# A change to a kernel

A Trainium2 kernel in Tile for eight cores. Each change is traced through the code before it is run; then its result is given, and at the end why.

## The inputs

From the reference program:

~~~python
D_MODEL = 1024
BATCH = 1
SEQ = 512
DEPTH = 2
N_META = 16
EPS = 1e-6
A_HEADS = 4
A_WIDTH = D_MODEL
A_HEAD_DIM = A_WIDTH // A_HEADS
A_CHUNK = 64
B_WIDTH = D_MODEL
B_BLOCKS = 8
B_BLOCK_DIM = B_WIDTH // B_BLOCKS
B_CONV = 4
LRU_C = 8.0
C_HEADS = D_MODEL // 128
C_QK_DIM = D_MODEL // (2 * C_HEADS)
C_V_DIM = 2 * C_QK_DIM
ROT_DIM = C_QK_DIM // 4
ROPE_THETA = 500000.0
Q_BLOCK = 128
D_FF = 4 * D_MODEL
N_AB = (DEPTH + 1) // 2
N_C = DEPTH // 2
AB_SPLITS = [A_WIDTH, A_WIDTH, A_WIDTH, A_WIDTH, A_HEADS, A_HEADS, B_WIDTH, B_WIDTH]
AB_IN = sum(AB_SPLITS)
C_SPLITS = [C_HEADS * 2 * C_QK_DIM, C_HEADS * 2 * C_QK_DIM, C_HEADS * C_V_DIM]
C_IN = sum(C_SPLITS)
kernel_name = "hybrid_mlstm_rglru_diffattn_trunk"
~~~

The reference program's inputs, by name, type and shape, before any split over the cores:

~~~text
x: bfloat16 [1, 512, 1024]
meta_tokens: bfloat16 [16, 1024]
norm_mix: bfloat16 [2, 1024]
norm_mlp: bfloat16 [2, 1024]
norm_final: bfloat16 [1024]
ab_w_in: bfloat16 [1, 1024, 6152]
ab_if_bias: bfloat16 [1, 8]
mlstm_norm: bfloat16 [1, 1024]
lru_conv_w: bfloat16 [1, 4, 1024]
lru_conv_b: bfloat16 [1, 1024]
lru_w_r: bfloat16 [1, 8, 128, 128]
lru_b_r: bfloat16 [1, 1024]
lru_w_i: bfloat16 [1, 8, 128, 128]
lru_b_i: bfloat16 [1, 1024]
lru_lambda: bfloat16 [1, 1024]
ab_w_out: bfloat16 [1, 2048, 1024]
c_w_in: bfloat16 [1, 1024, 3072]
c_lambda: bfloat16 [1, 4, 64]
c_subln: bfloat16 [1, 128]
c_w_out: bfloat16 [1, 1024, 1024]
mlp_w1: bfloat16 [2, 1024, 4096]
mlp_w2: bfloat16 [2, 4096, 1024]
~~~

## The kernel

This version passes the check below.

~~~python
import contextlib
import math
import ml_dtypes
import numpy as np
import concourse.bass as bass
from concourse import mybir
G8 = [list(range(8))]
BF = mybir.dt.bfloat16
F32 = mybir.dt.float32
ACT = mybir.ActivationFunctionType
ALU = mybir.AluOpType
AX = mybir.AxisListType
T = 528
NM = 16
HT = 264
QW = 272
HS = (256, 272)
CS = (256, 128, 144)
CO = (0, 256, 384)
SEQ = 512
D = 1024
KT = 8
EPS = 1e-6
LAM_INIT = 0.8 - 0.6 * math.exp(-0.3 * 1)
NEG = -1e30
C8 = ("core_a", "core_b", "hbm")
C4 = ("core_a", "core_b")
def input_shard_spec():
    return {
        "norm_mlp": (None, C8),
        "norm_final": (C8,),
        "mlstm_norm": (None, C4),
        "lru_conv_w": (None, None, C8),
        "lru_conv_b": (None, C8),
        "lru_w_r": (None, C8, None, None),
        "lru_b_r": (None, C8),
        "lru_w_i": (None, C8, None, None),
        "lru_b_i": (None, C8),
        "lru_lambda": (None, C8),
        "ab_w_out": (None, None, C8),
        "c_w_out": (None, None, C8),
        "mlp_w1": (None, None, C8),
        "mlp_w2": (None, C8, None),
    }
def _tables():
    bf = ml_dtypes.bfloat16
    ident = np.eye(128, dtype=np.float32)
    cap = np.zeros((2, 128, 5, QW), np.float32)
    for p in range(2):
        for i in range(5):
            s = 128 * i + np.arange(128)[:, None]
            t = 256 * p + np.arange(QW)[None, :]
            cap[p, :, i, :] = np.where(s <= t, 0.0, NEG)
    j = np.arange(128)
    caus = np.where(np.arange(144)[None, :] <= j[:, None] + 16, 0.0, NEG)
    caut = caus[:, 0:128].T
    tri = np.where(np.arange(16)[:, None] <= np.arange(16)[None, :], 0.0, NEG)
    inv = np.power(np.float32(500000.0), -np.arange(0, 16, 2, dtype=np.float32) / np.float32(16)).astype(np.float32)
    ang = np.arange(T, dtype=np.float32)[None, :] * inv[:, None]
    cos = np.ones((128, T), np.float32)
    sin = np.zeros((128, T), np.float32)
    rot = np.zeros((128, 128), np.float32)
    for c in range(2):
        for i in range(8):
            a, b = 64 * c + i, 64 * c + 8 + i
            cos[a] = cos[b] = np.cos(ang[i])
            sin[a] = sin[b] = np.sin(ang[i])
            rot[b, a] = -1.0
            rot[a, b] = 1.0
    return {
        "ident": ident.astype(bf),
        "cap": cap.astype(bf),
        "caus": np.concatenate([caus, caut], axis=1).astype(bf),
        "tri": tri.astype(bf),
        "cos": cos,
        "sin": sin,
        "rot": rot.astype(bf),
    }
def kernel(tc, ins, outs):
    nc = tc.nc
    out = outs[0]
    tb = {k: nc.inline_tensor(v, name="tbl_" + k) for k, v in _tables().items()}
    V, S, PE, GP, SP = nc.vector, nc.scalar, nc.tensor, nc.gpsimd, nc.sync
    pid = nc.partition_id()
    head = pid // 2
    par = pid % 2
    with contextlib.ExitStack() as stk:
        wp = stk.enter_context(tc.sbuf_pool(name="w", bufs=1))
        hp_ = stk.enter_context(tc.sbuf_pool(name="h", bufs=1))
        mix = contextlib.ExitStack()
        ap = mix.enter_context(tc.sbuf_pool(name="a0", bufs=1))
        rp = mix.enter_context(tc.sbuf_pool(name="r0", bufs=2))
        def W(shape, name, dt=BF):
            return wp.tile(shape, dt, name=name)
        def A(shape, name, dt=F32, tag=None):
            return ap.tile(shape, dt, name=name, tag=tag or name)
        def Hh(n, name, tag=None):
            return [hp_.tile([128, m], F32, name=f"{name}{p}", tag=f"{tag or name}{p}") for p, m in enumerate(n)]
        S.preload_act_table_set("natural_log_exp_and_others")
        x = ins["x"]
        win = ins["ab_w_in"]
        def load_cols(name, off, n, src=win):
            t = W([128, KT, n], name)
            SP.dma_start(out=t[:], in_=src[0, :, bass.ds(off, n)].rearrange("(k p) c -> p k c", p=128))
            return t
        xr = [A([128, D], f"xr{i}", BF) for i in range(5)]
        SP.dma_start(out=xr[0][0:NM, :], in_=ins["meta_tokens"][:, :])
        SP.dma_start(out=xr[0][NM:128, :], in_=x[0, 0:112, :])
        ident = W([128, 128], "ident")
        SP.dma_start(out=ident[:], in_=tb["ident"][:, :])
        for i in range(1, 4):
            SP.dma_start(out=xr[i][:], in_=x[0, 128 * i - 16:128 * i + 112, :])
        SP.dma_start(out=xr[4][0:16, :], in_=x[0, 496:512, :])
        prow = W([14, 128], "prow")
        grow = W([8, 128], "grow")
        S.dma_start(out=grow[:], in_=ins["norm_mix"][0, :].rearrange("(k p) -> k p", p=128))
        ifb = W([128, 8], "ifb")
        GP.dma_start(out=ifb[:], in_=ins["ab_if_bias"][0:1, :].partition_broadcast(128).squeeze(1))
        GP.dma_start(out=prow[0:4, :], in_=ins["lru_conv_w"][0, :, :])
        for r_, src in ((4, ins["lru_conv_b"][0:1, :]), (5, ins["lru_b_r"][0:1, :]), (6, ins["lru_b_i"][0:1, :]),
                        (7, ins["lru_lambda"][0:1, :])):
            GP.dma_start(out=prow[r_:r_ + 1, :], in_=src)
        GP.dma_start(out=prow[8:10, :], in_=ins["mlstm_norm"][0, :].rearrange("(k p) -> k p", p=128))
        GP.dma_start(out=prow[10:12, :], in_=ins["norm_mlp"][:, :])
        GP.dma_start(out=prow[12:13, :], in_=ins["norm_mix"][1:2, bass.ds(pid * 128, 128)])
        GP.dma_start(out=prow[13:14, :], in_=ins["c_subln"][0:1, :])
        gfb = W([128, 128], "gfb")
        GP.dma_start(out=gfb[:], in_=ins["norm_final"][:].unsqueeze(0).partition_broadcast(128).squeeze(1))
        lvb = W([128, 256], "lvb")
        GP.dma_start(out=lvb[:], in_=ins["c_lambda"][0:1].rearrange("o a b -> o (a b)").partition_broadcast(128).squeeze(1))
        wg = load_cols("wg", 4096, 8)
        wxb = load_cols("wxb", 4104 + pid * 128, 128)
        wgt = load_cols("wgt", 5128 + pid * 128, 128)
        wo = load_cols("wo", 3072 + head * 256, 256)
        wk = load_cols("wk", 1024 + head * 256, 256)
        wr = W([128, 128], "wr")
        SP.dma_start(out=wr[:], in_=ins["lru_w_r"][0, 0, :, :])
        wi = W([128, 128], "wi")
        SP.dma_start(out=wi[:], in_=ins["lru_w_i"][0, 0, :, :])
        cap = W([128, 5, QW], "cap")
        SP.dma_start(out=cap[:], in_=tb["cap"][bass.ds(par, 1), :, :, :].rearrange("o p i t -> p (o i) t"))
        wq = load_cols("wq", head * 256, 256)
        wv = load_cols("wv", 2048 + head * 256, 256)
        wout = W([128, 16, 128], "wout")
        SP.dma_start(out=wout[:, 0:8, :], in_=ins["ab_w_out"][0, 0:1024, :].rearrange("(k p) c -> p k c", p=128))
        SP.dma_start(out=wout[:, 8:16, :], in_=ins["ab_w_out"][0, 1024:2048, :].rearrange("(k p) c -> p k c", p=128))
        xs = A([128, 5, 128], "xs", BF)
        SP.dma_start(out=xs[0:NM, 0, :], in_=ins["meta_tokens"][:, bass.ds(pid * 128, 128)])
        SP.dma_start(out=xs[NM:128, 0, :], in_=x[0, 0:112, bass.ds(pid * 128, 128)])
        SP.dma_start(out=xs[:, 1:4, :], in_=x[0, 112:496, bass.ds(pid * 128, 128)].rearrange("(i p) c -> p i c", p=128))
        SP.dma_start(out=xs[0:16, 4, :], in_=x[0, 496:512, bass.ds(pid * 128, 128)])
        w1, w2 = [], []
        def load_mlp(l):
            a = W([128, KT, 512], f"w1_{l}")
            if l:
                V.memset(a[:, 0:8:4, 0:1], 0.0)
            SP.dma_start(out=a[:, 0:4, :], in_=ins["mlp_w1"][l, 0:512, :].rearrange("(k p) c -> p k c", p=128))
            SP.dma_start(out=a[:, 4:8, :], in_=ins["mlp_w1"][l, 512:1024, :].rearrange("(k p) c -> p k c", p=128))
            b = W([128, 4, D], f"w2_{l}")
            if l:
                V.memset(b[:, 0:4:2, 0:1], 0.0)
            SP.dma_start(out=b[:, 0:2, :], in_=ins["mlp_w2"][l, 0:256, :].rearrange("(k p) c -> p k c", p=128))
            SP.dma_start(out=b[:, 2:4, :], in_=ins["mlp_w2"][l, 256:512, :].rearrange("(k p) c -> p k c", p=128))
            w1.append(a)
            w2.append(b)
        load_mlp(0)
        wcq = load_cols("wcq", pid * 128, 128, ins["c_w_in"])
        wck = load_cols("wck", 1024 + pid * 128, 128, ins["c_w_in"])
        wcv = load_cols("wcv", 2048 + pid * 128, 128, ins["c_w_in"])
        cosb = W([128, T], "cosb", F32)
        SP.dma_start(out=cosb[:], in_=tb["cos"][:, :])
        sinb = W([128, T], "sinb", F32)
        SP.dma_start(out=sinb[:], in_=tb["sin"][:, :])
        rot = W([128, 128], "rot")
        SP.dma_start(out=rot[:], in_=tb["rot"][:, :])
        caus = W([128, 272], "caus")
        SP.dma_start(out=caus[:], in_=tb["caus"][:, :])
        tri = W([16, 16], "tri")
        SP.dma_start(out=tri[:], in_=tb["tri"][:, :])
        wco = W([128, 8, 128], "wco")
        SP.dma_start(out=wco[:], in_=ins["c_w_out"][0].rearrange("(k p) c -> p k c", p=128))
        ones = W([128, 128], "ones")
        V.memset(ones[:], 1.0)
        ones8 = W([8, 128], "ones8", F32)
        V.memset(ones8[:], 1.0 / D)
        onesv = W([128, 128], "onesv")
        V.memset(onesv[:], 1.0 / 128)
        ones_d = W([128, 1], "ones_d")
        V.memset(ones_d[:], 1.0 / D)
        epsc = W([128, 1], "epsc", F32)
        V.memset(epsc[:], EPS)
        def mm(ps, pairs):
            n = len(pairs)
            for i, (l, r) in enumerate(pairs):
                PE.matmul(ps, lhsT=l, rhs=r, start=(i == 0), stop=(i == n - 1))
        def rpow(o, i, e=-0.5):
            S.activation(o, i, ACT.Ln, bias=epsc[0:o.shape[0], :])
            S.activation(o, o, ACT.Exp, scale=e)
        mps = contextlib.ExitStack()
        psum = mps.enter_context(tc.psum_pool(name="ps0", bufs=4))
        def P2():
            return psum.tile([128, 2, 512], F32, name="ps")
        def both(w_):
            ps = P2()
            for p in range(2):
                mm(ps[:, p, 0:HT], [(w_(k), hnT[:, k, HT * p:HT * p + HT]) for k in range(KT)])
            return ps
        def own(w_):
            ps = P2()
            for c in range(2):
                mm(ps[:, c, 0:QW], [(w_[:, k, 128 * c:128 * c + 128], hnq[:, k, :]) for k in range(KT)])
            return ps
        def h2v(t):
            return t.rearrange("p (a b) -> p a b", a=2)
        c0 = math.sqrt(2.0 / math.pi)
        KN = [128, 128, 128, 128, 16]
        ET = mybir.EngineType
        CW, CB, BR, BI, LM, MN, NM0, NM1, NX1, SUB = 0, 4, 5, 6, 7, 8, 10, 11, 12, 13
        l0 = contextlib.ExitStack()
        l0.enter_context(tc.manual_schedule(engines={ET.PE, ET.Activation, ET.DVE}))
        wsrc = A([128, 512], "wsrc", BF)
        V.memset(wsrc[:], 1.0)
        wps = P2()
        def warm0(n):
            for _ in range(n):
                PE.matmul(wps[:, 0, :], lhsT=ones[:], rhs=wsrc[:], start=True, stop=True)
        gT = A([128, KT, 1], "gT", BF)
        hnT = A([128, KT, T], "hnT", BF)
        hnq = A([128, KT, QW], "hnq", BF)
        xbp = A([128, T + 3], "xbp", BF)
        V.memset(xbp[:, 0:3], 0.0)
        warm0(3)
        pp = psum.tile([128, 2, 1024], BF, name="ps")
        PE.transpose(pp[:, 0, 0:8], grow[:, :], ident[0:8, 0:8])
        V.tensor_copy(gT[:, :, 0], pp[:, 0, 0:8])
        gTf = A([128, KT], "gTf")
        V.tensor_copy(gTf[:], pp[:, 0, 0:8])
        sts, hrs, tps = {}, {}, {}
        def rows(i):
            n = KN[i]
            junk = rp.tile([128, D], BF, name="junk")
            sts[i] = rp.tile([128, 2], F32, name="st", bufs=5)
            if i == 2:
                V.scalar_tensor_tensor(out=junk[0:n, :], in0=xr[i][0:n, :], scalar=1.0 / D, in1=xr[i][0:n, :], op0=ALU.mult, op1=ALU.mult,
                                       accum_out=sts[i][0:n, 0:1])
            else:
                S.activation(junk[0:n, :], xr[i][0:n, :], ACT.Square, scale=1.0 / 32, accum_out=sts[i][0:n, 0:1])
            rpow(sts[i][0:n, 1:2], sts[i][0:n, 0:1])
        def turn_rows(i):
            n = KN[i]
            hr = rp.tile([128, D], BF, name="hr")
            V.tensor_scalar_mul(hr[0:n, :], xr[i][0:n, :], sts[i][0:n, 1:2])
            tps[i] = psum.tile([128, KT, 256], BF, name="ps")
            for k in range(KT):
                PE.transpose(tps[i][:, k, 0:n], hr[0:n, 128 * k:128 * k + 128], ident[0:n, 0:n])
        def put_rows(i):
            n = KN[i]
            m = 4 if i == 3 else KT
            V.tensor_mul(hnT[:, 0:m, 128 * i:128 * i + n], tps[i][:, 0:m, 0:n], gT[:, 0:m].to_broadcast([128, m, n]))
            for k in range(m, KT):
                S.activation(hnT[:, k, 128 * i:128 * i + n], tps[i][:, k, 0:n], ACT.Copy, scale=gTf[:, k:k + 1])
        wgr = W([128, KT, 2, 64], "wgr")
        ibf = W([128, 1], "ibf", F32)
        for g in range(2):
            GP.tensor_copy(wgr[:, :, g, :], wg[:, :, bass.ds(head + 4 * g, 1)].to_broadcast([128, KT, 64]))
        rows(0)
        rows(1)
        turn_rows(0)
        warm0(2)
        for i in range(2, 5):
            rows(i)
        turn_rows(1)
        put_rows(0)
        warm0(1)
        turn_rows(2)
        put_rows(1)
        warm0(1)
        turn_rows(3)
        put_rows(2)
        gps = P2()
        def gates(p):
            mm(gps[:, p, 0:HT], [(wgr[:, k, :, :].rearrange("p a b -> p (a b)"), hnT[:, k, HT * p:HT * p + HT]) for k in range(KT)])
        turn_rows(4)
        put_rows(3)
        put_rows(4)
        gates(0)
        gates(1)
        pf = W([128, 14], "pf", F32)
        pp = psum.tile([128, 2, 1024], BF, name="ps")
        PE.transpose(pp[:, 0, 0:14], prow[:, :], ident[0:14, 0:14])
        for g in range(2):
            GP.tensor_copy(ibf[64 * g:64 * g + 64, :], ifb[64 * g:64 * g + 64, bass.ds(head + 4 * g, 1)])
        V.tensor_copy(hnq[:], hnT[:, :, bass.ds(par * 256, QW)])
        V.tensor_copy(pf[:], pp[:, 0, 0:14])
        xps = both(lambda k: wxb[:, k, :])
        F = A([128, T], "F")
        Gt = A([128, T], "Gt")
        M = A([128, T], "M")
        zmin = A([128, T], "zmin")
        lnv = A([128, T], "lnv")
        lo, hi = slice(0, 64), slice(64, 128)
        S.activation(h2v(lnv[hi, :]), gps[hi, :, 0:HT], ACT.Abs, bias=ibf[hi, :])
        S.activation(lnv[hi, :], lnv[hi, :], ACT.Exp, scale=-1.0)
        S.activation(lnv[hi, :], lnv[hi, :], ACT.Ln, bias=1.0)
        S.copy(h2v(xbp[:, 3:3 + T]), xps[:, :, 0:HT])
        V.tensor_scalar(out=h2v(zmin[hi, :]), in0=gps[hi, :, 0:HT], scalar1=ibf[hi, :], scalar2=0.0, op0=ALU.add, op1=ALU.min)
        diag = W([128, 4, 128], "diag")
        for jj in range(4):
            V.tensor_scalar_mul(diag[:, jj, :], ident[:], pf[:, CW + jj:CW + jj + 1])
        V.tensor_tensor_scan(F[hi, :], zmin[hi, :], lnv[hi, :], 0.0, ALU.add, ALU.subtract)
        for r_ in (lo, hi):
            V.scalar_tensor_tensor(out=h2v(Gt[r_, :]), in0=gps[lo, :, 0:HT], scalar=ibf[lo, :], in1=h2v(F[hi, :]), op0=ALU.add, op1=ALU.subtract)
        nbg = W([128, 2], "nbg", F32)
        V.tensor_scalar_mul(nbg[:], pf[:, BR:BI + 1], 0.5)
        sp_t = W([128, 4], "sp_t", F32)
        S.activation(sp_t[:, 0:1], pf[:, LM:LM + 1], ACT.Abs)
        S.activation(sp_t[:, 1:2], sp_t[:, 0:1], ACT.Exp, scale=-1.0)
        S.activation(sp_t[:, 2:3], sp_t[:, 1:2], ACT.Ln, bias=1.0)
        V.tensor_scalar(out=sp_t[:, 3:4], in0=pf[:, LM:LM + 1], scalar1=-1.0, scalar2=0.0, op0=ALU.mult, op1=ALU.max)
        sp4 = W([128, 2], "sp4", F32)
        V.tensor_add(sp4[:, 0:1], sp_t[:, 2:3], sp_t[:, 3:4])
        V.tensor_scalar_mul(sp4[:, 1:2], sp4[:, 0:1], -4.0)
        V.tensor_scalar_mul(sp4[:, 0:1], sp4[:, 0:1], 4.0)
        gx = A([128, T], "gx")
        gg = A([128, T], "gg")
        gtp = both(lambda k: wgt[:, k, :])
        S.activation(h2v(gg[:]), gtp[:, :, 0:HT], ACT.Square)
        S.copy(h2v(gx[:]), gtp[:, :, 0:HT])
        S.preload_act_table_set("exp_and_others")
        cps = P2()
        for p in range(2):
            mm(cps[:, p, 0:HT], [(diag[:, jj, :], xbp[:, jj + HT * p:jj + HT * p + HT]) for jj in range(4)])
        xc = A([128, T], "xc")
        xcb = A([128, T], "xcb", BF)
        V.tensor_scalar_add(h2v(xcb[:]), cps[:, :, 0:HT], pf[:, CB:CB + 1])
        tho = A([128, 2, QW], "tho")
        ops = own(wo)
        S.activation(tho[:], ops[:, :, 0:QW], ACT.Tanh, scale=0.5)
        V.tensor_scalar(out=gg[:], in0=gg[:], scalar1=0.044715 * c0, scalar2=c0, op0=ALU.mult, op1=ALU.add)
        V.tensor_mul(gg[:], gg[:], gx[:])
        V.tensor_scalar_add(h2v(xc[:]), cps[:, :, 0:HT], pf[:, CB:CB + 1])
        V.tensor_tensor_scan(M[:], Gt[:], Gt[:], 0.0, ALU.max, ALU.max)
        qsl = bass.ds(par * 256, QW)
        nmq = A([128, QW], "nmq")
        V.tensor_scalar_mul(nmq[:], M[:, qsl], -1.0)
        rps, ips = P2(), P2()
        for ps, w_ in ((rps, wr), (ips, wi)):
            for p in range(2):
                PE.matmul(ps[:, p, 0:HT], lhsT=w_[:], rhs=xcb[:, HT * p:HT * p + HT], start=True, stop=True)
        Ti = A([128, T], "Ti")
        Tr = A([128, T], "Tr")
        T2 = A([128, T], "T2")
        ga = A([128, T], "ga")
        a2 = A([128, T], "a2")
        kT = A([128, 2, T], "kT", BF)
        qT = A([128, 2, QW], "qT", BF)
        vv = A([128, 5, 256], "vv", BF)
        S.activation(h2v(Tr[:]), rps[:, :, 0:HT], ACT.Tanh, scale=0.5, bias=nbg[:, 0:1])
        S.activation(h2v(Ti[:]), ips[:, :, 0:HT], ACT.Tanh, scale=0.5, bias=nbg[:, 1:2])
        S.activation(ga[:], Tr[:], ACT.Exp, scale=sp4[:, 1:2], bias=sp4[:, 1:2])
        S.activation(T2[:], Tr[:], ACT.Tanh, scale=sp4[:, 0:1], bias=sp4[:, 0:1])
        S.activation(a2[:], ga[:], ACT.Square)
        S.activation(gg[:], gg[:], ACT.Tanh)
        S.preload_act_table_set("natural_log_exp_and_others")
        kps = [both(lambda k, c=c: wk[:, k, 128 * c:128 * c + 128]) for c in range(2)]
        gcol = A([128, 5], "gcol")
        ar = A([128, 5, QW], "ar")
        em = A([128, QW], "em")
        def decay(i):
            n = KN[i]
            V.scalar_tensor_tensor(out=ar[0:n, i, :], in0=nmq[0:n, :], scalar=gcol[0:n, i:i + 1], in1=cap[0:n, i, :], op0=ALU.add, op1=ALU.min)
        for i in range(5):
            n = KN[i]
            jk = rp.tile([128, 128], F32, name="jk")
            V.scalar_tensor_tensor(out=jk[0:n, 0:n], in0=Gt[0:n, 128 * i:128 * i + n], scalar=1.0, in1=ident[0:n, 0:n],
                                   op0=ALU.mult, op1=ALU.mult, accum_out=gcol[0:n, i:i + 1])
        decay(0)
        V.scalar_tensor_tensor(out=xc[:], in0=Ti[:], scalar=1.0, in1=xc[:], op0=ALU.add, op1=ALU.mult)
        decay(1)
        V.scalar_tensor_tensor(out=a2[:], in0=a2[:], scalar=1.0, in1=T2[:], op0=ALU.add, op1=ALU.mult)
        V.scalar_tensor_tensor(out=gg[:], in0=gg[:], scalar=1.0, in1=gx[:], op0=ALU.add, op1=ALU.mult)
        S.copy(h2v(kT[:, 0, :]), kps[0][:, :, 0:HT])
        S.activation(a2[:], a2[:], ACT.Ln, scale=1.0 / 16)
        S.activation(a2[:], a2[:], ACT.Exp, scale=0.5)
        for i in range(2, 5):
            decay(i)
        for r_ in (lo, hi):
            V.tensor_sub(em[r_, :], nmq[hi, :], F[hi, qsl])
        V.tensor_mul(a2[:], a2[:], xc[:])
        hs = A([128, T], "hs")
        V.tensor_tensor_scan(hs[:], ga[:], a2[:], 0.0, ALU.mult, ALU.add)
        yb = A([128, T], "yb", BF)
        V.tensor_mul(yb[:], hs[:], gg[:])
        ya_all = [A([128, 8, QW], f"ya_all{c}", BF) for c in range(2)]
        yb_all = A([128, 8, T], "yb_all", BF)
        ya = [A([128, QW], f"ya{c}", BF) for c in range(2)]
        with tc.collective(replica_groups=G8, shared_outs=[ya_all[0][:], ya_all[1][:], yb_all[:]], sems=3) as cc:
            inc = cc.remote_dma_broadcast_einops(yb_all[:], yb[:], remote_sem=cc.sems[2], repeat="R p f -> S p R f")
            cc.wait_inc(cc.sems[2], inc, acquire=[yb_all[:]])
            Dm = A([128, 5, QW], "Dm", BF)
            qps = own(wq)
            S.copy(h2v(kT[:, 1, :]), kps[1][:, :, 0:HT])
            S.copy(qT[:], qps[:, :, 0:QW])
            S.activation(Dm[:, 0:4, :], ar[:, 0:4, :], ACT.Exp)
            S.activation(Dm[0:16, 4, :], ar[0:16, 4, :], ACT.Exp)
            S.activation(em[:], em[:], ACT.Exp)
            sd = A([128, 5, QW], "sd", BF)
            sps = []
            def inner(j):
                ps = P2()
                m = 2 if j < 2 else 1
                for i in range(2 * j, 2 * j + m):
                    n = KN[i]
                    mm(ps[0:n, i - 2 * j, 0:QW], [(kT[:, c, 128 * i:128 * i + n], qT[:, c, :]) for c in range(2)])
                n = KN[2 * j]
                sl = slice(2 * j, 2 * j + m)
                V.scalar_tensor_tensor(out=sd[0:n, sl, :], in0=ps[0:n, 0:m, 0:QW], scalar=1.0 / 16,
                                       in1=Dm[0:n, sl, :], op0=ALU.mult, op1=ALU.mult)
            def vals(i0, i1):
                ps = P2()
                n = KN[i0]
                ps_v = ps[:].rearrange("p a (b v) -> p (a b) v", b=2)
                for i in range(i0, i1):
                    mm(ps_v[0:n, i - i0, :], [(hnT[:, k, 128 * i:128 * i + n], wv[:, k, :]) for k in range(KT)])
                S.copy(vv[0:n, i0:i1, :], ps_v[0:n, 0:i1 - i0, :])
            vals(0, 2)
            inner(0)
            inner(1)
            inner(2)
            vlp = P2()
            vl = A([128, 2, 16], "vl", BF)
            for c in range(2):
                mm(vlp[:, 0, 16 * c:16 * c + 16], [(wv[:, k, 128 * c:128 * c + 128], hnT[:, k, 512:528]) for k in range(KT)])
            S.copy(vl[:], vlp[:, 0, 0:32].rearrange("p (c t) -> p c t", c=2))
            vals(2, 4)
            vlt = psum.tile([128, 2 * D], BF, name="ps")
            for c in range(2):
                PE.transpose(vlt[0:16, 128 * c:128 * c + 128], vl[:, c, :], ident[:])
            S.copy(vv[0:16, 4, :], vlt[0:16, 0:256])
            den = P2()
            num = [P2(), P2()]
            mm(den[:, 0, 0:QW], [(ones[0:KN[i], :], sd[0:KN[i], i, :]) for i in range(5)])
            for c in range(2):
                mm(num[c][:, 0, 0:QW], [(vv[0:KN[i], i, 128 * c:128 * c + 128], sd[0:KN[i], i, :]) for i in range(5)])
            rin = A([128, QW], "rin")
            rin2 = A([128, QW], "rin2", BF)
            mnh = W([128, 2], "mnh", F32)
            V.tensor_scalar_mul(mnh[:], pf[:, MN:MN + 2], 0.5)
            S.activation(rin[:], den[:, 0, 0:QW], ACT.Abs)
            V.tensor_max(rin[:], rin[:], em[:])
            hh = A([128, 2, QW], "hh")
            sqa = A([128, 2, QW], "sqa", BF)
            S.activation(rin2[:], rin[:], ACT.Square, scale=math.sqrt(EPS))
            for c in range(2):
                V.scalar_tensor_tensor(out=hh[:, c, :], in0=tho[:, c, :], scalar=1.0, in1=num[c][:, 0, 0:QW], op0=ALU.add, op1=ALU.mult)
                S.activation(sqa[:, c, :], hh[:, c, :], ACT.Square, scale=1.0 / 32)
            ps = P2()
            mm(ps[:, 0, 0:QW], [(ident[:], rin2[:])] + [(ones[:], sqa[:, c, :]) for c in range(2)])
            ra = A([128, QW], "ra")
            S.activation(ra[:], ps[:, 0, 0:QW], ACT.Ln)
            S.activation(ra[:], ra[:], ACT.Exp, scale=-0.5)
            for c in range(2):
                V.scalar_tensor_tensor(out=ya[c][:], in0=hh[:, c, :], scalar=mnh[:, c:c + 1], in1=ra[:], op0=ALU.mult, op1=ALU.mult)
                inc = cc.remote_dma_broadcast_einops(ya_all[c][:], ya[c][:], remote_sem=cc.sems[c], repeat="R p f -> S p R f")
                cc.wait_inc(cc.sems[c], inc, acquire=[ya_all[c][:]])
            h0 = Hh(HS, "h0")
            hps = psum.tile([128, 2 * D], BF, name="ps")
            for i in range(5):
                n = KN[i]
                PE.transpose(hps[:, 128 * i:128 * i + n], xs[0:n, i, :], ident[0:n, 0:n])
            for p in range(2):
                S.copy(h0[p][:], hps[:, 256 * p:256 * p + HS[p]])
        sub_s = W([128, 1], "sub_s", F32)
        V.tensor_scalar_mul(sub_s[:], pf[:, SUB:SUB + 1], 1.0 - LAM_INIT)
        lp = W([128, 2, 64], "lp", F32)
        lv4 = lvb[:].rearrange("p (a b) -> p a b", a=4)
        V.tensor_mul(lp[:, 0, :], lv4[:, 0, :], lv4[:, 1, :])
        V.tensor_mul(lp[:, 1, :], lv4[:, 2, :], lv4[:, 3, :])
        ls = W([128, 2], "ls", F32)
        V.tensor_reduce(out=ls[:], in_=lp[:], axis=AX.X, op=ALU.add)
        le = W([128, 2], "le", F32)
        S.activation(le[:], ls[:], ACT.Exp)
        nlam = W([128, 1], "nlam", F32)
        V.tensor_sub(nlam[:], le[:, 1:2], le[:, 0:1])
        V.tensor_scalar_add(nlam[:], nlam[:], -LAM_INIT)
        l0.close()
        mps.close()
        mix.close()
        ap = stk.enter_context(tc.sbuf_pool(name="a1", bufs=1, reuse_waits="tile"))
        rp = stk.enter_context(tc.sbuf_pool(name="r1", bufs=2, reuse_waits="tile"))
        stk.enter_context(tc.manual_schedule(engines={ET.PE, ET.Activation, ET.DVE}))
        L1 = (256, 256)
        def pair(lead, name, ns, dt=BF):
            return [A(lead + [n], f"{name}{p}", dt) for p, n in enumerate(ns)]
        def gathered(name, ns):
            return pair([128, 8], name + "_all", ns), pair([8], name + "_ss", ns, F32)
        psx = contextlib.ExitStack()
        psum = psx.enter_context(tc.psum_pool(name="ps1", bufs=7, reuse_waits="tile"))
        wbank = psum.tile([128, 512], F32, name="wb", bufs=1)
        def bank(dt=F32):
            return psum.tile([128, 512 if dt == F32 else 1024], dt, name="ps")
        def warm(n):
            for _ in range(n):
                PE.matmul(wbank[:, 0:512], lhsT=ident[:], rhs=w1[0][:, 0, :], start=True, stop=True)
        def bcast(dst, src, pat, **kw):
            sem = sems.pop()
            inc = cc.remote_dma_broadcast_einops(dst[:], src[:], remote_sem=sem, **{kw.get("how", "repeat"): pat})
            cc.wait_inc(sem, inc, acquire=[dst[:]])
        class Norm:
            def __init__(self, name, ns, bufs):
                self.ns, self.all, self.ss, self.sq = ns, bufs[0], bufs[1], {}
                self.hg, self.row = pair([128], name + "_hg", ns), pair([1], name + "_row", ns, F32)
            def send(self, p, h, gcol):
                V.tensor_scalar_mul(self.hg[p][:], h[:], gcol)
                bcast(self.all[p], self.hg[p], "R p f -> S p R f")
            def squares(self, p, h):
                self.sq[p] = rp.tile([128, QW], BF, name="sq")
                S.activation(self.sq[p][:, 0:self.ns[p]], h[:], ACT.Square)
            def send_ss(self, p):
                n = self.ns[p]
                ps = bank()
                PE.matmul(ps[0:1, 0:n], lhsT=ones[:, 0:1], rhs=self.sq[p][:, 0:n], start=True, stop=True)
                V.tensor_copy(self.row[p][:], ps[0:1, 0:n])
                bcast(self.ss[p], self.row[p], "R p f -> S (R p) f")
            def rstd(self, p, out_, e):
                n = self.ns[p]
                ps = bank()
                PE.matmul(ps[:, 0:n], lhsT=ones8[:], rhs=self.ss[p][:], start=True, stop=True)
                rpow(out_, ps[:, 0:n], e)
        class Mlp:
            def __init__(self, l, ns, order, chunks, recv):
                self.l, self.ns, self.recv, self.chunks = l, ns, recv, chunks
                self.x, self.y = order
                self.act = pair([128, 4], "act_", ns)
                self.part = pair([128, 8], "part_", [c[2] for c in chunks])
                self.rb = pair([128], "rb_", ns, F32)
            def up(self, p, f, nrm):
                n = self.ns[p]
                ps = bank()
                mm(ps[:, 0:n], [(w1[self.l][:, k, 128 * f:128 * f + 128], nrm.all[p][:, k, :]) for k in range(KT)])
                if f == 0:
                    nrm.rstd(p, self.rb[p][:], -0.5)
                rl = rp.tile([128, QW], BF, name="rl")
                V.scalar_tensor_tensor(out=rl[:, 0:n], in0=ps[:, 0:n], scalar=0.0, in1=self.rb[p][:], op0=ALU.max, op1=ALU.mult)
                S.activation(self.act[p][:, f, :], rl[:, 0:n], ACT.Square)
            def down(self, j, dts):
                p, o, n = self.chunks[j]
                pss = [bank() for _ in dts]
                for lo_, hi_ in ((0, 3), (3, 4)):
                    for ps, dt_ in zip(pss, dts):
                        for f in range(lo_, hi_):
                            PE.matmul(ps[:, 0:n], lhsT=w2[self.l][:, f, 128 * dt_:128 * dt_ + 128], rhs=self.act[p][:, f, o:o + n],
                                      start=(f == 0), stop=(f == 3))
                for ps, dt_ in zip(pss, dts):
                    if dt_ % 2:
                        V.tensor_copy(self.part[j][:, dt_, :], ps[:, 0:n])
                    else:
                        S.copy(self.part[j][:, dt_, :], ps[:, 0:n])
            def exchange(self, j):
                bcast(self.recv[j], self.part[j], "R p S f -> S p R f", how="rearrange")
            def run(self, nrm, fold):
                x_, y_ = self.x, self.y
                for f in range(4):
                    self.up(x_, f, nrm)
                    if f == 0 and self.l == 0:
                        load_mlp(1)
                self.up(y_, 0, nrm)
                for dt_ in range(8):
                    self.down(0, [dt_])
                self.exchange(0)
                for f in range(1, 4):
                    self.up(y_, f, nrm)
                fold = iter(fold)
                next(fold)
                self.down(1, [0, 1, 2])
                next(fold)
                for dt_ in range(3, 8):
                    self.down(1, [dt_])
                self.exchange(1)
                for dt_ in range(8):
                    self.down(2, [dt_])
                self.exchange(2)
        n1 = Norm("n1", HS, gathered("n1", HS))
        h1 = Hh(HS, "h1")
        ops = [bank() for p in range(2)]
        for p in range(2):
            for c in range(8):
                PE.matmul(ops[p][:, 0:HS[p]], lhsT=wout[:, 8 + c, :], rhs=yb_all[:, c, 256 * p:256 * p + HS[p]], start=(c == 0), stop=False)
        warm(8)
        for c in range(2):
            for p in range(2):
                for hd in range(4):
                    PE.matmul(ops[p][:, 0:HS[p]], lhsT=wout[:, 2 * hd + c, :], rhs=ya_all[c][:, 2 * hd + p, 0:HS[p]], start=False, stop=(hd == 3 and c == 1))
        with tc.collective(replica_groups=G8, shared_outs=[t[:] for t in n1.all + n1.ss], sems=4) as cc:
            sems = list(cc.sems)
            for p in range(2):
                V.tensor_add(h1[p][:], ops[p][:, 0:HS[p]], h0[p][:])
                n1.send(p, h1[p], pf[:, NM0:NM0 + 1])
                n1.squares(p, h1[p])
                n1.send_ss(p)
        warm(3)
        FS = (256, 128, 128)
        recv0 = pair([128, 8], "recv0_", CS)
        n2 = Norm("n2", CS, gathered("n2", CS))
        yc_all = pair([128, 8], "yc_all", L1)
        n3 = Norm("n3", L1, gathered("n3", L1))
        recv1 = pair([128, 8], "recv1_", FS)
        fin_all = [A([128, 8, 65 * n // 128], f"fin_all{j}", F32) for j, n in enumerate(FS)]
        shared = recv0 + n2.all + n2.ss + yc_all + n3.all + n3.ss + recv1 + fin_all
        cc = stk.enter_context(tc.collective(replica_groups=G8, shared_outs=[t[:] for t in shared], sems=len(shared)))
        sems = list(cc.sems)
        m0 = Mlp(0, HS, (0, 1), ((0, 0, 256), (1, 0, 128), (1, 128, 144)), recv0)
        g2 = pf[:, NX1:NX1 + 1]
        h2 = Hh(CS, "h2")
        def total0(j):
            n = CS[j]
            p, o, _ = m0.chunks[j]
            ps = bank()
            mm(ps[:, 0:n], [(ident[:], recv0[j][:, r, :]) for r in range(8)])
            V.tensor_add(h2[j][:], ps[:, 0:n], h1[p][:, o:o + n])
            n2.send(j, h2[j], g2)
            n2.squares(j, h2[j])
        def fold0():
            total0(0)
            yield
            n2.send_ss(0)
            yield
        m0.run(n1, fold0())
        rb2 = pair([128], "rbc", CS, F32)
        qf = A([128, 640], "qf", BF)
        kf = A([128, T], "kf", BF)
        vc = A([128, 5, 129], "vc", BF)
        V.memset(vc[:, :, 128:129], 1.0)
        qz = A([128, 2, 4, 16], "qz", BF)
        kz = A([128, 2, 16], "kz", BF)
        V.memset(qz[:], 0.0)
        V.memset(kz[:], 0.0)
        et = [A([16, 2, 128], f"et{i}", BF) for i in range(4)]
        for i in range(4):
            V.memset(et[i][:], 0.0)
        rcol = A([128, 5], "rcol")
        BLK = ([0, 1], [2], [3, 4])
        def proj(w_, p):
            ps = bank()
            mm(ps[:, 0:CS[p]], [(w_[:, k, :], n2.all[p][:, k, :]) for k in range(KT)])
            return ps
        def rope(ps, p, sc):
            n = CS[p]
            sl = slice(CO[p], CO[p] + n)
            ca = rp.tile([128, QW], BF, name="ca")
            cb = rp.tile([128, QW], BF, name="cb")
            V.scalar_tensor_tensor(out=ca[:, 0:n], in0=ps[:, 0:n], scalar=sc, in1=cosb[:, sl], op0=ALU.mult, op1=ALU.mult)
            V.scalar_tensor_tensor(out=cb[:, 0:n], in0=ps[:, 0:n], scalar=sc, in1=sinb[:, sl], op0=ALU.mult, op1=ALU.mult)
            return ca, cb
        def turn(cs, p):
            n = CS[p]
            ps = bank()
            mm(ps[:, 0:n], [(ident[:], cs[0][:, 0:n]), (rot[:], cs[1][:, 0:n])])
            return ps
        def scaled(ps, p, dst):
            n = CS[p]
            V.tensor_mul(dst[:, CO[p]:CO[p] + n], ps[:, 0:n], rb2[p][:])
        def rcols(p):
            ps = bank()
            for b in BLK[p]:
                o, n = 128 * b - CO[p], KN[b]
                PE.matmul(ps[0:n, b:b + 1], lhsT=n2.ss[p][:, o:o + n], rhs=ones8[:, 0:1], start=True, stop=True)
            for n, b0, b1 in (((128, 0, 2),), ((128, 2, 3),), ((128, 3, 4), (16, 4, 5)))[p]:
                rpow(rcol[0:n, b0:b1], ps[0:n, b0:b1])
        def values(p, b):
            o, n = 128 * b - CO[p], KN[b]
            ps = bank()
            mm(ps[0:n, 0:128], [(n2.all[p][:, k, o:o + n], wcv[:, k, :]) for k in range(KT)])
            return b, n, ps
        def values_out(v_):
            b, n, ps = v_
            S.activation(vc[0:n, b, 0:128], ps[0:n, 0:128], ACT.Copy, scale=rcol[0:n, b:b + 1])
        q0 = proj(wcq, 0)
        cq = rope(q0, 0, 0.125)
        total0(1)
        k0 = proj(wck, 0)
        n2.send_ss(1)
        total0(2)
        ck = rope(k0, 0, 1.0)
        v0 = values(0, 0)
        n2.rstd(0, rb2[0][:], -0.5)
        n2.send_ss(2)
        q0, k0 = turn(cq, 0), turn(ck, 0)
        scaled(q0, 0, qf)
        scaled(k0, 0, kf)
        v1 = values(0, 1)
        rcols(0)
        values_out(v0)
        values_out(v1)
        for p in (1, 2):
            q1 = proj(wcq, p)
            cq = rope(q1, p, 0.125)
            k1 = proj(wck, p)
            ck = rope(k1, p, 1.0)
            n2.rstd(p, rb2[p][:], -0.5)
            q1 = turn(cq, p)
            scaled(q1, p, qf)
            k1 = turn(ck, p)
            scaled(k1, p, kf)
        for c in range(2):
            cs = slice(64 * c, 64 * c + 64)
            V.tensor_copy(kz[cs, c, :], kf[cs, 512:528])
            V.tensor_copy(qz[cs, c, :, :], qf[cs, 128:640].rearrange("p (i q) -> p i q", i=4)[:, :, 0:16])
        v2 = [values(p, b) for p in (1, 2) for b in BLK[p]]
        rcols(1)
        rcols(2)
        for v_ in v2:
            values_out(v_)
        psx.close()
        yc = pair([128], "yc", L1)
        with tc.psum_pool(name="psa", bufs=1, reuse_waits="tile") as psa:
            sa, st, po, dg, e, o, so = {}, {}, {}, {}, {}, {}, {}
            def two(ap_):
                return ap_.rearrange("p (c k) -> p c k", c=2)
            def scores(i):
                q_ = 16 + 128 * i
                nk = min(128 * i + 144, 512)
                ps = sa[i] = psa.tile([128, 2, 512], F32, name="sa", bufs=2)
                for c in range(2):
                    cs = slice(64 * c, 64 * c + 64)
                    PE.matmul(ps[:, c, 0:nk], lhsT=qf[cs, q_:q_ + 128], rhs=kf[cs, 0:nk], start=True, stop=False)
                for c in range(2):
                    PE.matmul(ps[:, c, 128 * i:nk], lhsT=ident[:], rhs=caus[:, 0:nk - 128 * i], start=False, stop=True)
                if i == 3:
                    po[3] = psa.tile([128, 512], F32, name="po", bufs=2)
                    ex = two(po[3][:, 260:292])
                    PE.matmul(ex, lhsT=qf[:, q_:q_ + 128], rhs=kz[:], start=True, stop=False)
                    PE.matmul(ex, lhsT=ident[:], rhs=caus[:, 128:144].unsqueeze(1).to_broadcast([128, 2, 16]), start=False, stop=True)
            def maxima(i):
                nk = min(128 * i + 144, 512)
                nm = rp.tile([128, 2], F32, name="nm")
                V.tensor_reduce(out=nm[:], in_=sa[i][:, :, 0:nk], axis=AX.X, op=ALU.max, negate=True)
                if i == 3:
                    nx = rp.tile([128, 2], F32, name="nx")
                    V.tensor_reduce(out=nx[:], in_=two(po[3][:, 260:292]), axis=AX.X, op=ALU.max, negate=True)
                    V.tensor_tensor(out=nm[:], in0=nm[:], in1=nx[:], op=ALU.min)
                dg[i] = rp.tile([128, 2, 128], BF, name="dg")
                for c in range(2):
                    V.tensor_scalar_mul(dg[i][:, c, :], ident[:], nm[:, c:c + 1])
            def turned(i):
                q_ = 16 + 128 * i
                sT = st[i] = psa.tile([128, 2, 512], F32, name="st")
                for b in range(i + 1):
                    for c in range(2):
                        cs = slice(64 * c, 64 * c + 64)
                        PE.matmul(sT[:, c, 128 * b:128 * b + 128], lhsT=kf[cs, 128 * b:128 * b + 128], rhs=qf[cs, q_:q_ + 128], start=(b == 0), stop=False)
                for c in range(2):
                    PE.matmul(sT[:, c, 128 * i:128 * i + 128], lhsT=ident[:], rhs=caus[:, 144:272], start=False, stop=False)
            def tri_of(i):
                return two(po[3][0:16, 300:332] if i == 3 else st[i][0:16, 0, 480:512])
            def weights(i):
                w_ = 128 * (i + 1)
                sT = st[i]
                tr = tri_of(i)
                PE.matmul(tr, lhsT=kf[:, w_:w_ + 16], rhs=qz[:, :, i, :], start=(i == 3), stop=False)
                PE.matmul(tr, lhsT=ident[0:16, 0:16], rhs=tri[:].unsqueeze(1).to_broadcast([16, 2, 16]), start=False, stop=False)
                PE.matmul(tr, lhsT=ones[:, 0:16], rhs=dg[i][:, :, 112:128], start=False, stop=(i == 3))
                for c in range(2):
                    PE.matmul(sT[:, c, 0:w_].rearrange("p (b q) -> p b q", q=128), lhsT=ones[:],
                              rhs=dg[i][:, c, :].unsqueeze(1).to_broadcast([128, i + 1, 128]), start=False, stop=True)
                e[i] = rp.tile([128, 2, 512], BF, name="e", bufs=2)
                for c in range(2):
                    S.activation(e[i][:, c, 0:w_], sT[:, c, 0:w_], ACT.Exp)
                S.activation(et[i][:, :, 112:128], tr, ACT.Exp)
            def mix_values(i):
                if i == 2:
                    po[2] = psa.tile([128, 512], F32, name="po", bufs=2)
                elif i < 2:
                    po[i] = psa.tile([128, 512], F32, name=f"po{i}", tag="sa", bufs=2)
                for c in range(2):
                    mm(po[i][:, 129 * c:129 * c + 129], [(e[i][:, c, 128 * b:128 * b + 128], vc[:, b, :]) for b in range(i + 1)]
                       + [(et[i][:, c, :], vc[0:16, i + 1, :])])
            def combine(i):
                rl = rp.tile([128, 2], F32, name="rls")
                V.reciprocal(rl[:], po[i][:, 128:258:129])
                t1 = rp.tile([128, 128], F32, name="t1")
                V.tensor_scalar(out=t1[:], in0=po[i][:, 129:257], scalar1=rl[:, 1:2], scalar2=nlam[:], op0=ALU.mult, op1=ALU.mult)
                o[i] = rp.tile([128, 128], F32, name="o")
                V.scalar_tensor_tensor(out=o[i][:], in0=po[i][:, 0:128], scalar=rl[:, 0:1], in1=t1[:], op0=ALU.mult, op1=ALU.add)
                jo = rp.tile([128, 128], BF, name="jo")
                so[i] = rp.tile([128, 1], F32, name="so")
                S.activation(jo[:], o[i][:], ACT.Square, scale=1.0 / math.sqrt(128.0), accum_out=so[i][:])
                rpow(so[i][:], so[i][:])
            def subnorm(i):
                yq = rp.tile([128, 128], BF, name="yq")
                V.tensor_scalar_mul(yq[:], o[i][:], so[i][:])
                pt = po[i][:, 340:404].bitcast(BF)
                PE.transpose(pt, yq[:], ident[:])
                V.tensor_scalar_mul(yc[i // 2][:, 128 * (i % 2):128 * (i % 2) + 128], pt, sub_s[:])
            scores(3)
            scores(2)
            maxima(3)
            turned(3)
            maxima(2)
            weights(3)
            scores(1)
            turned(2)
            maxima(1)
            weights(2)
            scores(0)
            mix_values(3)
            turned(1)
            maxima(0)
            weights(1)
            combine(3)
            mix_values(2)
            turned(0)
            weights(0)
            combine(2)
            mix_values(1)
            subnorm(3)
            combine(1)
            mix_values(0)
            subnorm(2)
            bcast(yc_all[1], yc[1], "R p f -> S p R f")
            combine(0)
            subnorm(1)
            subnorm(0)
            bcast(yc_all[0], yc[0], "R p f -> S p R f")
        psum = psx.enter_context(tc.psum_pool(name="ps2", bufs=7, reuse_waits="tile"))
        wbank = psum.tile([128, 512], F32, name="wb", bufs=1)
        h3 = Hh(L1, "h3", "h0")
        gm = pf[:, NM1:NM1 + 1]
        warm(4)
        for p in (1, 0):
            ps = bank()
            mm(ps[:, 0:256], [(wco[:, c, :], yc_all[p][:, c, :]) for c in range(8)])
            if p:
                V.tensor_add(h3[1][:, 0:112], ps[:, 0:112], h2[1][:, 16:128])
                V.tensor_add(h3[1][:, 112:256], ps[:, 112:256], h2[2][:])
            else:
                V.tensor_add(h3[0][:, 0:240], ps[:, 0:240], h2[0][:, 16:256])
                V.tensor_add(h3[0][:, 240:256], ps[:, 240:256], h2[1][:, 0:16])
            n3.send(p, h3[p], gm)
            n3.squares(p, h3[p])
            n3.send_ss(p)
            warm(3 if p else 5)
        identf = A([128, 128], "identf", F32)
        V.tensor_copy(identf[:], ident[:])
        m1 = Mlp(1, L1, (1, 0), ((1, 0, 256), (0, 128, 128), (0, 0, 128)), recv1)
        fin = [A([128, 65 * n // 128], f"fin{j}", F32) for j, n in enumerate(FS)]
        fps = {}
        def residual(j):
            p, o, n = m1.chunks[j]
            ps = fps[j] = bank()
            for t in range(n // 128):
                PE.matmul(ps[:, 128 * t:128 * t + 128], lhsT=h3[p][:, o + 128 * t:o + 128 * t + 128], rhs=identf[:], start=(t == 0), stop=False)
        def total1(j):
            n = FS[j]
            m = n // 128
            ps = fps[j]
            for t in range(m):
                for r in range(8):
                    PE.matmul(ps[:, 128 * t:128 * t + 128], lhsT=recv1[j][:, r, 128 * t:128 * t + 128], rhs=ident[:], start=False, stop=(t == m - 1 and r == 7))
            V.tensor_tensor(out=fin[j][:, 0:64 * m].bitcast(BF).rearrange("p (t d) -> p t d", t=m), in0=ps[:, 0:n].rearrange("p (t d) -> p t d", t=m),
                            in1=gfb[:].unsqueeze(1).to_broadcast([128, m, 128]), op=ALU.mult)
            for t in range(m):
                jo = rp.tile([128, 128], BF, name="jo")
                S.activation(jo[:], ps[:, 128 * t:128 * t + 128], ACT.Square, scale=1.0 / 32, accum_out=fin[j][:, 64 * m + t:64 * m + t + 1])
            bcast(fin_all[j], fin[j], "R p f -> S p R f")
        def store(j):
            p, o, n = m1.chunks[j]
            m = n // 128
            ms = rp.tile([128, 2], F32, name="ms")
            V.tensor_reduce(out=ms[:, 0:m], in_=fin_all[j][:, :, 64 * m:65 * m].rearrange("p r m -> p m r"), axis=AX.X, op=ALU.add)
            rf = rp.tile([128, 2], F32, name="rf")
            rpow(rf[:, 0:m], ms[:, 0:m])
            for t in range(m):
                i = 2 * p + o // 128 + t
                ot = wp.tile([128, 8, 128], BF, name=f"ot{i}", tag=("wq", "wk", "wv", "wo")[i])
                V.tensor_scalar_mul(ot[:], fin_all[j][:, :, 64 * t:64 * t + 64].bitcast(BF), rf[:, t:t + 1])
                SP.dma_start(out=out[0, 128 * i:128 * i + 128, :], in_=ot[:].rearrange("p r d -> p (r d)"))
        def fold1():
            residual(0)
            total1(0)
            yield
            residual(1)
            yield
        m1.run(n3, fold1())
        residual(2)
        total1(1)
        warm(5)
        total1(2)
        store(0)
        store(1)
        store(2)
        psx.close()
~~~

## The check

Each version is built for the chip and then run in the instruction-level simulator with its race detector on. The run must end, and the outputs must be finite and agree with the reference within bounds. A version can fail by a data race, a semaphore race, a deadlock, NaN or inf, wrong values, a read of memory that it has not written, or a refusal by the build. The simulator fills memory that was never written with NaN and refuses most reads of bytes that still belong to an earlier tile. Tile gives a tile its slot at its first write; tiles of one tag take their slots in the order in which the code first writes them, while other ready work may be reordered; a deadlock over slots is found when the kernel is built.

## Change 1, to the kernel above

~~~diff
--- before.py
+++ after.py
@@ -639,7 +639,6 @@
         for i in range(4):
             V.memset(et[i][:], 0.0)
         rcol = A([128, 5], "rcol")
-        BLK = ([0, 1], [2], [3, 4])
         def proj(w_, p):
             ps = bank()
             mm(ps[:, 0:CS[p]], [(w_[:, k, :], n2.all[p][:, k, :]) for k in range(KT)])
@@ -660,21 +659,24 @@
         def scaled(ps, p, dst):
             n = CS[p]
             V.tensor_mul(dst[:, CO[p]:CO[p] + n], ps[:, 0:n], rb2[p][:])
-        def rcols(p):
+        def rcols(blocks):
             ps = bank()
-            for b in BLK[p]:
+            for p, b, col in blocks:
                 o, n = 128 * b - CO[p], KN[b]
-                PE.matmul(ps[0:n, b:b + 1], lhsT=n2.ss[p][:, o:o + n], rhs=ones8[:, 0:1], start=True, stop=True)
-            for n, b0, b1 in (((128, 0, 2),), ((128, 2, 3),), ((128, 3, 4), (16, 4, 5)))[p]:
-                rpow(rcol[0:n, b0:b1], ps[0:n, b0:b1])
+                PE.matmul(ps[0:n, col:col + 1], lhsT=n2.ss[p][:, o:o + n], rhs=ones8[:, 0:1], start=True, stop=True)
+            c0_, c1_ = blocks[0][2], blocks[-1][2] + 1
+            rpow(rcol[:, c0_:c1_], ps[:, c0_:c1_])
         def values(p, b):
             o, n = 128 * b - CO[p], KN[b]
             ps = bank()
             mm(ps[0:n, 0:128], [(n2.all[p][:, k, o:o + n], wcv[:, k, :]) for k in range(KT)])
             return b, n, ps
-        def values_out(v_):
+        def values_out(v_, vec=False):
             b, n, ps = v_
-            S.activation(vc[0:n, b, 0:128], ps[0:n, 0:128], ACT.Copy, scale=rcol[0:n, b:b + 1])
+            if vec:
+                V.tensor_scalar_mul(vc[0:n, b, 0:128], ps[0:n, 0:128], rcol[0:n, b:b + 1])
+            else:
+                S.activation(vc[0:n, b, 0:128], ps[0:n, 0:128], ACT.Copy, scale=rcol[0:n, b:b + 1])
         q0 = proj(wcq, 0)
         cq = rope(q0, 0, 0.125)
         total0(1)
@@ -689,7 +691,7 @@
         scaled(q0, 0, qf)
         scaled(k0, 0, kf)
         v1 = values(0, 1)
-        rcols(0)
+        rcols([(0, 0, 0), (0, 1, 1)])
         values_out(v0)
         values_out(v1)
         for p in (1, 2):
@@ -702,15 +704,16 @@
             scaled(q1, p, qf)
             k1 = turn(ck, p)
             scaled(k1, p, kf)
+        v2 = [values(1, 2)]
+        rcols([(1, 2, 2), (2, 3, 3), (2, 3, 4), (2, 4, 4)])
         for c in range(2):
             cs = slice(64 * c, 64 * c + 64)
             V.tensor_copy(kz[cs, c, :], kf[cs, 512:528])
             V.tensor_copy(qz[cs, c, :, :], qf[cs, 128:640].rearrange("p (i q) -> p i q", i=4)[:, :, 0:16])
-        v2 = [values(p, b) for p in (1, 2) for b in BLK[p]]
-        rcols(1)
-        rcols(2)
-        for v_ in v2:
-            values_out(v_)
+        v2 += [values(2, 3), values(2, 4)]
+        values_out(v2[0])
+        values_out(v2[1], True)
+        values_out(v2[2])
         psx.close()
         yc = pair([128], "yc", L1)
         with tc.psum_pool(name="psa", bufs=1, reuse_waits="tile") as psa:
@@ -744,7 +747,7 @@
                     V.tensor_scalar_mul(dg[i][:, c, :], ident[:], nm[:, c:c + 1])
             def turned(i):
                 q_ = 16 + 128 * i
-                sT = st[i] = psa.tile([128, 2, 512], F32, name="st")
+                sT = st[i] = st.get(i) or psa.tile([128, 2, 512], F32, name="st")
                 for b in range(i + 1):
                     for c in range(2):
                         cs = slice(64 * c, 64 * c + 64)
@@ -789,10 +792,15 @@
             def subnorm(i):
                 yq = rp.tile([128, 128], BF, name="yq")
                 V.tensor_scalar_mul(yq[:], o[i][:], so[i][:])
-                pt = po[i][:, 340:404].bitcast(BF)
-                PE.transpose(pt, yq[:], ident[:])
-                V.tensor_scalar_mul(yc[i // 2][:, 128 * (i % 2):128 * (i % 2) + 128], pt, sub_s[:])
+                PE.transpose(po[i][:, 340:404].bitcast(BF), yq[:], ident[:])
+            def put(i):
+                S.activation(yc[i // 2][:, 128 * (i % 2):128 * (i % 2) + 128], po[i][:, 340:404].bitcast(BF), ACT.Copy, scale=sub_s[:])
+            def warm1(sT, n):
+                for _ in range(n):
+                    PE.matmul(sT[:, 0, :], lhsT=ones[:], rhs=w1[0][:, 0, :], start=True, stop=True)
             scores(3)
+            st[3] = psa.tile([128, 2, 512], F32, name="st")
+            warm1(st[3], 4)
             scores(2)
             maxima(3)
             turned(3)
@@ -815,18 +823,25 @@
             mix_values(1)
             subnorm(3)
             combine(1)
+            put(3)
             mix_values(0)
+            wst = psa.tile([128, 2, 512], F32, name="st")
+            warm1(wst, 2)
             subnorm(2)
+            put(2)
             bcast(yc_all[1], yc[1], "R p f -> S p R f")
             combine(0)
+            warm1(wst, 3)
             subnorm(1)
+            put(1)
             subnorm(0)
+            put(0)
             bcast(yc_all[0], yc[0], "R p f -> S p R f")
+            warm1(wst, 4)
         psum = psx.enter_context(tc.psum_pool(name="ps2", bufs=7, reuse_waits="tile"))
         wbank = psum.tile([128, 512], F32, name="wb", bufs=1)
         h3 = Hh(L1, "h3", "h0")
         gm = pf[:, NM1:NM1 + 1]
-        warm(4)
         for p in (1, 0):
             ps = bank()
             mm(ps[:, 0:256], [(wco[:, c, :], yc_all[p][:, c, :]) for c in range(8)])
@@ -839,7 +854,7 @@
             n3.send(p, h3[p], gm)
             n3.squares(p, h3[p])
             n3.send_ss(p)
-            warm(3 if p else 5)
+            warm(4)
         identf = A([128, 128], "identf", F32)
         V.tensor_copy(identf[:], ident[:])
         m1 = Mlp(1, L1, (1, 0), ((1, 0, 256), (0, 128, 128), (0, 0, 128)), recv1)
@@ -861,7 +876,8 @@
                             in1=gfb[:].unsqueeze(1).to_broadcast([128, m, 128]), op=ALU.mult)
             for t in range(m):
                 jo = rp.tile([128, 128], BF, name="jo")
-                S.activation(jo[:], ps[:, 128 * t:128 * t + 128], ACT.Square, scale=1.0 / 32, accum_out=fin[j][:, 64 * m + t:64 * m + t + 1])
+                V.scalar_tensor_tensor(out=jo[:], in0=ps[:, 128 * t:128 * t + 128], scalar=1.0 / D, in1=ps[:, 128 * t:128 * t + 128],
+                                       op0=ALU.mult, op1=ALU.mult, accum_out=fin[j][:, 64 * m + t:64 * m + t + 1])
             bcast(fin_all[j], fin[j], "R p f -> S p R f")
         def store(j):
             p, o, n = m1.chunks[j]
@@ -884,9 +900,9 @@
         m1.run(n3, fold1())
         residual(2)
         total1(1)
-        warm(5)
+        store(0)
+        warm(4)
         total1(2)
-        store(0)
         store(1)
         store(2)
         psx.close()
~~~

### Trace

1. Hunks in order.
 - `BLK` is removed. `rcols` takes (p, b, col) triples and does one `rpow` over all 128 partitions of `rcol`.
 - `values_out` gains a VectorE path.
 - `rcols(0)` is re-expressed. The later calls become one merged call placed after `values(1, 2)`, and the `kz`/`qz` copies move after it.
 - `turned` reuses a pre-made `st[i]`.
 - `subnorm` loses its PSUM read, which becomes `put(i)` on ScalarE. `warm1` writes bank 0 of an "st" tile.
 - `warm(4)` before the `wco` loop goes, and the later counts become 4.
 - `total1` moves the square sum from ScalarE to `V.scalar_tensor_tensor`.
 - `store(0)` moves ahead of `total1(2)`.

2. Does the merged `rcols` read unwritten PSUM rows? The call is `[(1, 2, 2), (2, 3, 3), (2, 3, 4), (2, 4, 4)]`.
 - Block 2: o = 256-256 = 0, n = 128, column 2.
 - Block 3: o = 384-384 = 0, n = 128, column 3, and again column 4.
 - Block 4: o = 512-384 = 128, n = 16, column 4, rows 0:16. `ss[2]` is 144 wide, so 128:144 fits.
 Column 4 therefore holds 128 finite rows before `rpow(rcol[:, c0_:c1_], ...)`, and the filler triple is what covers rows 16:128. Each start=True clears written bits and leaves data, as the Trainium skill's PSUM page says, so columns 2 and 3 survive. Block 4's start overwrites only its own 16 rows. The values used, `rcol[0:16, 4]`, are the right ones.

3. Do all uses of `BLK` go? It was read in `rcols` and in the `v2` list, and both are rewritten. The first call `[(0, 0, 0), (0, 1, 1)]` fills columns 0:2 of bank rows 0:128, as before.

4. Can the new bank order in "ps1" block? Trip p = 2 takes five banks (q1, k1, rstd, two turns). `values(1, 2)` and `rcols` make seven, so `values(2, 3)` takes the slot of q1, whose readers are the two `rope` operations already queued ahead. `values(2, 4)` takes k1's slot, likewise drained by `rope`. The `rcols` matmuls need `n2.ss[2]`, which `n2.rstd(2, ...)` had already waited for on the tensor queue. `values_out(v2[1], True)` has one PSUM tensor and a [128,1] SBUF scalar, a legal VectorE form. No cycle is formed.

5. Does the warm-up spoil `st[3]`? `warm1(st[3], 4)` sets bits over 512 columns of bank 0. `turned(3)` then issues b=0, c=0 with start=True and M=128, clearing the whole bank in all four quadrants. Blocks b=1..3 then meet clear bits and overwrite. The closing line is `start=(b == 0)`. `st.get(2)` is None for the other trips, so they take a new tile.

6. Slots of "psa": "sa" 2×2 banks, "st" 2, "po" 2, eight in all, unchanged. "st" is first written as st[3], st[2], st[1], st[0], wst. wst needs the exps of `weights(0)`, and `mix_values(0)`, queued ahead on the tensor engine, already needs `e[0]` and `et[0]` from them. `w1[0]` is in a bufs=1 pool under its own tag and is still alive.

7. `subnorm`/`put`: does every transpose come before its read, and every `put` before its broadcast? yc[1] gets i=3 and i=2, with `put(3)` and `put(2)` ahead of `bcast(yc_all[1], ...)`. yc[0] gets `put(1)` and `put(0)` ahead of its broadcast. `o` and `so` have two slots: o[1] takes o[3]'s after `subnorm(3)`, o[0] takes o[2]'s after `subnorm(2)`, both queued first. ScalarE may read bf16 from PSUM, and `sub_s` is a per-partition scale. Column 340 starts at byte 1360, a multiple of 4.

8. Warm-ups in "ps2": `wbank` takes its slot later, but 7 + 1 banks still fit, and nothing reads it.

9. The square sum in `total1`. The new line is `V.scalar_tensor_tensor(out=jo[:], in0=ps[:, 128 * t:...], scalar=1.0 / D, in1=ps[:, 128 * t:...], ..., accum_out=...)`. Where do in0 and in1 live? `ps = fps[j]`, and `residual` sets `fps[j] = bank()`, a tile of the PSUM pool "ps2". Both tensor inputs are in PSUM. The Trainium skill's PSUM page states that a VectorE instruction may take at most one tensor input from PSUM, and that with two the second is read as zeros without an error. The exempt cases are pointer scalars and the match-value pairs; this is neither.

10. Does another line follow the same form legally? `rows(2)` uses the same instruction, but `xr[i]` is SBUF. The multiply above it in `total1` pairs `ps` with `gfb`, in SBUF. `inner`, `rope` and `combine` pair PSUM with SBUF each time. So this operand pair is new, and it is executed for j=0 (t=0,1), j=1 and j=2.

11. Consequence if the build lets it through with the chip's behaviour: the product is 0, so `fin[j][:, 64 * m + t]` is 0 on every core, `ms` is 0, and `rpow` gives (1e-6)^-0.5 = 1000. The output would be scaled by about 1000 times the residual's rms: finite and wrong. Whether the builder checks the operand pair is not in the printed lines.

12. `store(0)` earlier: it reads `fin_all[0]`, sent in `total1(0)` by every core before any core reaches `store`, so no cross-core cycle arises. `ms`, `rf` and the ot tags ("wv", "wo" for i=2,3) keep their uses. Semaphore pops stay 21 for 21 buffers.

13. Weighing: slots, waits and written rows close. One fault stands, certain on every schedule: two PSUM tensor inputs to one VectorE instruction in `total1`. As an operand pair that the hardware rules forbid, it is met first when the kernel is built, so a refusal is the forecast. Wrong values are the second possibility, should the operand get through.

Verdict before the run: the build refuses it (chance of passing: 24 in 100).

### Result

The version was refused by the build.

~~~text
AssertionError: scalar_tensor_tensor: in0 and in1 cannot both be in PSUM; an instruction reads at most one non-scalar input from PSUM (copy one to SBUF first)
~~~

## Trying a fix

Step 9 found this fault: the refused scalar_tensor_tensor is the one in total1, whose in0 and in1 are both slices of ps = fps[j], a PSUM bank. One copy in SBUF must feed it, which keeps the square sum on VectorE.

~~~diff
--- before.py
+++ after.py
@@ -877,5 +877,7 @@
             for t in range(m):
                 jo = rp.tile([128, 128], BF, name="jo")
-                V.scalar_tensor_tensor(out=jo[:], in0=ps[:, 128 * t:128 * t + 128], scalar=1.0 / D, in1=ps[:, 128 * t:128 * t + 128],
+                t1 = rp.tile([128, 128], F32, name="t1")
+                V.tensor_copy(t1[:], ps[:, 128 * t:128 * t + 128])
+                V.scalar_tensor_tensor(out=jo[:], in0=t1[:], scalar=1.0 / D, in1=t1[:],
                                        op0=ALU.mult, op1=ALU.mult, accum_out=fin[j][:, 64 * m + t:64 * m + t + 1])
             bcast(fin_all[j], fin[j], "R p f -> S p R f")
~~~

Both tensor inputs now lie in SBUF, the form that rows(2) already uses, and the copy has one PSUM input. The tile takes the existing two-slot tag t1 of combine with the same shape, so no space is added, and its accesses are all on VectorE in program order. Float32 keeps the sum's values. The remaining risk is a fault in the merged rcols, the warm-ups or the earlier store(0), which the refusal may have hidden. Chance of passing: 88 in 100.

The patched version passed the check.

The run confirms that with both inputs in SBUF the build accepts the instruction and the whole version passes; it was not run on a chip. The patch cures the fault. The square sum stays on VectorE, at the price of four added copies there, one for each pass of the loop over `t`. The merged `rcols`, the warm-ups and the earlier `store(0)` passed together with it, and no run tested one of them alone.

## Why change 1 failed

The rule that decides the case is that a VectorE instruction, the match-value pairs apart, takes at most one tensor input from PSUM. The Trainium skill's PSUM page gives it, and the builder asserts it. Pointer scalars do not count; the scalar here is an immediate, so nothing exempts the pair. Before the change, `S.activation(jo[:], ps[...], ACT.Square, scale=1.0 / 32, accum_out=...)` squared its single PSUM input.

On a chip. The build refuses this version, so no program exists and nothing reaches a chip.

The trace in hindsight. Step 9 decided it: it traced `ps` to `fps[j] = bank()` and applied the limit. Step 10 rightly separated the new line from `rows(2)` and from `inner`, `rope` and `combine`.

These recounts hold: 3+3+3+2+2+2+3+3 gives 21 shared buffers and 21 pops; column 340 starts at byte 1360; "psa" fills 4+2+2 banks; `values(2, 3)` is the eighth bank and takes the slot of q1.

Step 11 left open whether the builder checks the pair; the message settles that it does. Its zero sums and factor of 1000 are a branch that was not run. Step 12 says that every core sends `fin_all[0]` before any core reaches `store`, which holds: each core's send comes before its own `exchange(1)`, and `store(0)` stands behind `total1(1)`, whose reads of `recv1[1]` wait for every core's `exchange(1)`; the reads of `fin_all[0]` wait for the count. That no cross-core cycle arises holds too. The trace named no second fault, and the patched version keeps the merged `rcols`, the warm-ups, `put` and the earlier `store(0)`.

To carry over. Wherever a change writes a VectorE instruction with two tensor inputs, follow both inputs to the pools that hold them. At most one of them may be in PSUM, the match-value pairs apart; a pointer scalar is not counted.
